# A change to a kernel

A Trainium2 kernel in Tile. Each change is traced through the code before it is run; then its result is given, and at the end why.

## The inputs

From the reference program:

~~~python
D_MODEL = 2048
BATCH = 1
SEQ = 256
DEPTH = 1
DEC_BATCH = 8
DEC_SEQ = 8
PAST_LEN = 1024
PAGE_SIZE = 128
D_MIX = D_MODEL
D_HEAD_ATT = 64
D_ATT = D_MIX // 4
H_ATT = D_ATT // D_HEAD_ATT
Q_BLOCK = 128
D_SSD = D_MIX // 2
P_SSD = 64
H_SSD = D_SSD // P_SSD
G_SSD = 2
E_SSD = H_SSD // G_SSD
N_SSD = 128
SSD_CONV_W = 4
SSD_CONV_DIM = D_SSD + 2 * G_SSD * N_SSD
SSD_CHUNK = 128
C_CONF = D_MIX - D_ATT - D_SSD
CONF_W = 31
D_FF = 128 * ((8 * D_MODEL // 3 + 127) // 128)
FFN_CONV_W = 3
D_IN = 3 * D_ATT + D_SSD + SSD_CONV_DIM + H_SSD + 2 * C_CONF
EPS = 1e-6
kernel_name = "hybrid_stickbreak_ssd_conformer_step"
_first_inputs = setup_inputs
_narrow_inputs = setup_inputs
~~~

The reference program's inputs, by name, type and shape:

~~~text
x_prompt: float32 [1, 256, 2048]
x_sample: float32 [8, 8, 2048]
cache_k: float32 [1, 80, 128, 8, 64]
cache_v: float32 [1, 80, 128, 8, 64]
state_ssm: float32 [1, 8, 16, 64, 128]
state_ssd_conv: float32 [1, 8, 3, 1536]
state_conf_conv: float32 [1, 8, 30, 512]
state_ffn_conv: float32 [1, 8, 2, 5504]
page_table: int32 [8, 8]
norm_mix_g: float32 [1, 2048]
w_in: float32 [1, 2048, 5136]
att_logit_bias: float32 [1, 8]
att_norm_g: float32 [1, 512]
ssd_conv_w: float32 [1, 4, 1536]
ssd_conv_b: float32 [1, 1536]
ssd_dt_bias: float32 [1, 16]
ssd_a_log: float32 [1, 16]
ssd_d: float32 [1, 16]
ssd_norm_g: float32 [1, 1024]
conf_conv_w: float32 [1, 31, 512]
conf_conv_b: float32 [1, 512]
conf_ln_g: float32 [1, 512]
conf_ln_b: float32 [1, 512]
w_out: float32 [1, 2048, 2048]
norm_ffn_g: float32 [1, 2048]
w_up: float32 [1, 2048, 11008]
ffn_conv_w: float32 [1, 3, 5504]
ffn_conv_b: float32 [1, 5504]
w_down: float32 [1, 5504, 2048]
norm_final_g: float32 [2048]
~~~

## The kernel

This version passes the check below. Parts that the changes do not touch are left out, as marked.

~~~python
from contextlib import ExitStack
import numpy as np
import concourse.bass as bass
import concourse.bacc as bacc
import concourse.tile as tile
from concourse import mybir
from concourse.bass_utils import run_bass_kernel_spmd
F32 = mybir.dt.float32
F32R = mybir.dt.float32r
I32 = mybir.dt.int32
U32 = mybir.dt.uint32
AF = mybir.ActivationFunctionType
ALU = mybir.AluOpType
PSUM = bass.MemoryType.PSUM
P = 128
NT = 320
NS = 64
DM = 2048
KC = 16
FC = 43
EPS = 1e-6
NEG = -32768.0
RSQ0 = float(0x5F3759DF)
PAGES = 8
POOL = 80
RAWB, HIB, KVB = 4, 3, 2
GRP = [3, 8, 8, 8, 8, 8]
TT = [(0, 64), (64, 128), (192, 128)]
COLS = [("gffn", 16), ("gfin", 16), ("gatt", 4), ("sw", 48), ("sb", 12), ("sd", 8),
        ("gssd", 8), ("cw", 124), ("cb", 4), ("clg", 4), ("clb", 4), ("fw", 129), ("fb", 43),
        ("abias", 8), ("arow", 1), ("dtb", 16), ("alog", 16)]
COFF = {}
# ... lines 33 to 36 left out
NCOL = _o
def body(ctx, tc, a):
    nc = tc.nc
    V, S, T, G, D = nc.vector, nc.scalar, nc.tensor, nc.gpsimd, nc.sync
    def pool(name, bufs=1, space=None):
        if space is None:
            return ctx.enter_context(tc.tile_pool(name=name, bufs=bufs))
        return ctx.enter_context(tc.tile_pool(name=name, bufs=bufs, space=space))
    cp = pool("cp")
# ... lines 46 to 50 left out
    ones = cp.tile([P, P], F32, name="ones")
    nc.vector.memset(ones, 1.0)
    uid = [0]
    def nm(s):
        uid[0] += 1
        return f"{s}{uid[0]}"
    def mm(out, lhsT, rhs, start=False, stop=False):
        T.matmul(out, lhsT, rhs, start=start, stop=stop, skip_group_check=True)
    def tt(e, out, x, y, op):
        e.tensor_tensor(out=out, in0=x, in1=y, op=op)
    def stt(e, out, x, s, y, op0, op1):
        if e is G:
            assert op0 == ALU.mult and s == 1.0
            return tt(e, out, x, y, op1)
        e.scalar_tensor_tensor(out=out, in0=x, scalar=s, in1=y, op0=op0, op1=op1)
    def ts(e, out, x, s1, op0, s2=None, op1=None):
        if op1 is None:
            e.tensor_scalar(out, x, s1, None, op0=op0)
        else:
            e.tensor_scalar(out, x, s1, s2, op0=op0, op1=op1)
    def act(out, x, f, bias=0.0, scale=1.0):
        S.activation(out, x, f, bias=bias, scale=scale)
    def f32(x):
        return x.bitcast(F32)
    with tc.high_priority():
        warm = psx.tile([P, 512], F32, tag="mx", name="warm")
        for i in range(20):
            mm(warm[:, 0:P], ones, ones, start=True, stop=True)
    def t10(name, dt=F32):
        return big.tile([P, 8, NT], dt, tag="T10", name=name, bufs=8)
    x0 = [t10("x0a"), t10("x0b")]
    gm = cp.tile([P, KC], F32, name="gm")
    with tc.high_priority():
        D.dma_start(out=gm, in_=a["gm"])
    def xload(c, n):
        with tc.high_priority():
            D.dma_start(out=x0[c // 8][:, c % 8:c % 8 + n, :], in_=a["x"][:, c:c + n, :])
    xload(0, 2)
    cols = cp.tile([P, NCOL], F32, name="cols")
    def col(n, i=0, w=1):
        o = COFF[n][0]
        return cols[:, o + i:o + i + w]
    def wgran(src, nk, e=V):
        with tc.high_priority():
            raw = wp.tile([P, 1024], F32, tag="raw", name=nm("raw"), bufs=RAWB)
            lo = wp.tile([P, 1024], F32R, tag="lo", name=nm("lo"), bufs=HIB)
            hi = wp.tile([P, 1024], F32R, tag="hi", name=nm("hi"), bufs=HIB)
            n = nk * P
            D.dma_start(out=raw[:, :n], in_=src)
            act(hi[:, :n], raw[:, :n], AF.Copy)
            tt(e, lo[:, :n], raw[:, :n], f32(hi[:, :n]), ALU.subtract)
        return hi, lo, nk
    gens, done = [], []
    def spawn(g):
        gens.append(g)
        return g
    now = [0]
    def tick():
        now[0] += 1
        for g in list(gens):
            try:
                next(g)
            except StopIteration:
                gens.remove(g)
    def drain(*gs):
        while any(g in gens for g in gs):
            tick()
    def part(ps, gran, xh, xl, first, last):
        hi, lo, nk = gran
        for k in range(nk):
            h = hi[:, k * P:(k + 1) * P]
            l = lo[:, k * P:(k + 1) * P]
            mm(ps, h, xh[:, k, :], start=(first and k == 0))
            mm(ps, h, xl[:, k, :])
            mm(ps, l, xh[:, k, :], stop=(last and k == nk - 1))
            if k in (3, 7):
                tick()
    def mains(ps, parts):
        for i, (g, xh, xl) in enumerate(parts):
            part(ps, g, xh, xl, i == 0, i == len(parts) - 1)
    def pmain():
        return psm.tile([P, NT], F32, tag="mm", name=nm("mm"))
    def pmix(n=512):
        return psx.tile([P, n], F32, tag="mx", name=nm("mx"))
    def pav():
        return psx.tile([P, 512], F32, tag="av", name=nm("av"), bufs=2)
    def t320(n="t"):
        return rot.tile([P, NT], F32, tag="t320", name=nm(n), bufs=4)
    def rsq(ps, n, d, tag, wide=None):
# ... lines 140 to 142 left out
        else:
            v = rot.tile([P, n], F32, tag="rs_v" + tag, name=nm("v"))
            ri = rot.tile([P, n], I32, tag="rs_r" + tag, name=nm("r"))
            q = rot.tile([P, n], F32, tag="rs_q" + tag, name=nm("q"))
            r = ri.bitcast(F32)
        ts(V, v, ps, 1.0 / d, ALU.mult, EPS, ALU.add)
        V.tensor_scalar(ri, v.bitcast(I32), 1, None, op0=ALU.arith_shift_right)
        ts(V, ri, ri, -1.0, ALU.mult, RSQ0, ALU.add)
        for _ in range(3):
            tt(V, q, r, r, ALU.mult)
            stt(V, q, q, -0.5, v, ALU.mult, ALU.mult)
            stt(V, r, q, 1.5, r, ALU.add, ALU.mult)
        return r
    TS3 = [0, 64, 192]
    def tok_sum(ps, sq, start, stop):
        for i, t0 in enumerate(TS3):
            mm(ps[:, i:i + 1], sq[:, t0:t0 + P], one1, start=(start and i == 0), stop=stop)
    def tok_bcast(ps, r):
        for i, (t0, n) in enumerate(TT):
            mm(ps[:, t0:t0 + n], r[:, i:i + 1].to_broadcast([P, P]), ident[:, :n], start=(i == 0), stop=(i == 2))
    def c2(t, c):
        return t[c // 8][:, c % 8]
    def rms_sum(acc, n=1):
        ps = pmix()
        tok_sum(ps, acc, True, True)
        return rsq(ps[:, 0:3], 3, DM * n, "1")
    def rms_rows(r):
        pb = pmix()
        tok_bcast(pb, r)
        rb = rot.tile([P, NT], F32, tag="rb1", name=nm("rb"))
        V.tensor_copy(rb, pb[:, :NT])
        return rb
    xh = [t10("xha", F32R), t10("xhb", F32R)]
    xl = [t10("xla", F32R), t10("xlb", F32R)]
    def xsplit(c, n):
        with tc.high_priority():
            for c in range(c, c + n):
                act(c2(xh, c), c2(x0, c), AF.Copy, scale=gm[:, c:c + 1])
                stt(V, c2(xl, c), c2(x0, c), gm[:, c:c + 1], f32(c2(xh, c)), ALU.mult, ALU.subtract)
    xsplit(0, 2)
    first = [wgran(a["w_in"][0, 0], 8)]
# ... lines 184 to 196 left out
    it_i = cp.tile([P, P], I32, tag="scr", name="it_i", bufs=1)
    G.iota(it_i, [[1, P]], base=0, channel_multiplier=0)
    itf = cp.tile([P, P], F32, name="itf")
    G.tensor_copy(itf, it_i)
    ip_i = cp.tile([P, 1], I32, name="ip_i")
    G.iota(ip_i, [[0, 1]], base=0, channel_multiplier=1)
    ipf = cp.tile([P, 1], F32, name="ipf")
    G.tensor_copy(ipf, ip_i)
    ident = cp.tile([P, P], F32, name="ident")
    ts(G, ident, itf, ipf, ALU.is_equal)
    identr = cp.tile([P, P], F32R, name="identr")
    ts(G, identr, itf, ipf, ALU.is_equal)
    triU = cp.tile([P, P], F32, name="triU")
    ts(G, triU, itf, ipf, ALU.is_ge)
    triS = cp.tile([P, P], F32, name="triS")
    ts(G, triS, itf, ipf, ALU.is_lt)
    mkP = cp.tile([P, P], F32R, name="mkP")
    ts(G, mkP, itf, ipf, ALU.is_ge, NEG, ALU.mult)
    mkD = cp.tile([P, P], F32R, name="mkD")
    ts(G, mkD, itf, ipf, ALU.is_lt, NEG, ALU.mult)
    one1 = ones[:, 0:1]
    zero1 = cp.tile([P, 1], F32, name="zero1")
    V.memset(zero1, 0.0)
    blk2 = cp.tile([P, 32], F32, name="blk2")
    G.memset(blk2, 0.0)
    ts(G, blk2[:, 1:2], ipf, 64.0, ALU.is_ge)
    ts(G, blk2[:, 0:1], ipf, 64.0, ALU.is_lt)
    seqi = cp.tile([P, 1], I32, name="seqi")
    V.tensor_scalar(seqi, ip_i, 63, 3, op0=ALU.bitwise_and, op1=ALU.arith_shift_right)
    seqf = cp.tile([P, 1], F32, name="seqf")
    G.tensor_copy(seqf, seqi)
    smask2 = cp.tile([P, 8], F32, name="smask2")
    ts(G, smask2, itf[:, :8], seqf, ALU.is_equal)
    smask = smask2[:NS]
    same = cp.tile([NS, 8, 8], F32, name="same")
    G.tensor_copy(same, smask.unsqueeze(2).to_broadcast([NS, 8, 8]))
    samef = same.rearrange("p a b -> p (a b)")
    triU8 = cp.tile([NS, NS], F32, name="triU8")
    tt(G, triU8, triU[:NS, :NS], samef, ALU.mult)
    triS8 = cp.tile([NS, NS], F32, name="triS8")
    tt(G, triS8, triS[:NS, :NS], samef, ALU.mult)
    mk8 = cp.tile([P, NS], F32R, name="mk8")
    ts(G, mk8, itf[:, :NS], 0.0, ALU.mult)
    ts(G, mk8[:NS], triU8, 1.0, ALU.subtract, -NEG, ALU.mult)
    qi = cp.tile([P, 1], I32, name="qi")
    V.tensor_scalar(qi, ip_i, 7, None, op0=ALU.bitwise_and)
    qf = cp.tile([P, 1], F32, name="qf")
    G.tensor_copy(qf, qi)
    mkS = cp.tile([P, 8], F32, name="mkS")
    ts(G, mkS, itf[:, 0:8], qf, ALU.is_ge, NEG, ALU.mult)
    mod32 = cp.tile([P, 1], I32, name="mod32")
    V.tensor_scalar(mod32, ip_i, 31, None, op0=ALU.bitwise_and)
    modf = cp.tile([P, 1], F32, name="modf")
    G.tensor_copy(modf, mod32)
    sel16 = cp.tile([P, 16], F32, name="sel16")
    ts(G, sel16, itf[:, 0:16], modf, ALU.is_equal)
    onesr = cp.tile([P, P], F32R, name="onesr")
    half = cp.tile([P, P], F32R, name="half")
    hm2 = cp.tile([P, 8], F32, name="hm2")
    par_i = cp.tile([P, 2], I32, name="par_i")
    parf = cp.tile([P, 2], F32, name="parf")
    def g_ssdconst():
        ts(G, onesr, itf, 0.0, ALU.mult, 1.0, ALU.add)
        V.tensor_scalar(par_i[:, 0:1], ip_i, 1, None, op0=ALU.bitwise_and)
        V.tensor_scalar(par_i[:, 1:2], ip_i, 31, 1, op0=ALU.bitwise_and, op1=ALU.arith_shift_right)
        G.tensor_copy(parf, par_i)
        yield
        ts(G, half, itf, 64.0, ALU.is_ge, parf[:, 0:1], ALU.is_equal)
        ts(G, hm2, itf[:, :8], parf[:, 1:2], ALU.is_equal)
    blkT = cp.tile([P, 512], F32, name="blkT")
    def g_blkT():
        hd_i = blkT.bitcast(I32)
        G.iota(hd_i.rearrange("p (a b d) -> p a b d", a=4, b=2), [[32, 4], [1, 2], [0, 64]], base=0, channel_multiplier=0)
        yield
        V.tensor_copy(blkT, hd_i)
        ts(V, blkT, blkT, ipf, ALU.is_equal)
    wdt = cp.tile([P, KC, 32], F32, tag="scr", name="wdt", bufs=1)
    D.dma_start(out=wdt, in_=a["w_dt"])
    D.dma_start(out=cols, in_=a["cols"])
    tt(G, wdt, wdt, gm.unsqueeze(2).to_broadcast([P, KC, 32]), ALU.mult)
    pt = cp.tile([1, 64], I32, name="pt")
    D.dma_start(out=pt, in_=a["pt"])
    sst = cp.tile([P, 12, 8, 3], F32, name="sst")
    D.dma_start(out=sst, in_=a["sst"])
    sso = cp.tile([P, 12, 27], F32, name="sso")
    pq = pmix()
    def g_dtmm():
        for q in range(4):
            for j in range(4):
                k = 4 * q + j
                mm(pq[32 * j:32 * j + 32, :NT], wdt[:, k], c2(x0, k), start=(q == 0), stop=(q == 3))
            yield
    def s8(v):
        return v.rearrange("p (s t) -> p s t", s=8)
    def win(b):
        g0, g1 = [wgran(a["w_in"][b, kh], 8) for kh in range(2)]
        ps = pmain()
        mains(ps, [(g0, xh[0], xl[0]), (g1, xh[1], xl[1])])
        return ps
    def split(hi, lo, ch, src):
        act(hi[:, ch], src, AF.Copy)
        tt(V, lo[:, ch], src, f32(hi[:, ch]), ALU.subtract)
    def small(n, w=48):
        return rot.tile([P, w], F32, name=n)
    dt_, da, nacs, dec = (small(n) for n in ("dt_", "da", "nacs", "dec"))
    etp, ets = small("etp", 16), small("ets", 128)
    fac = small("fac", 16)
    acsr = rot.tile([P, NT], F32R, name="acsr")
    def g_dt():
# ... lines 306 to 308 left out
        pdt = pmix()
        for i, t0 in enumerate(TS3):
            mm(pdt[:, 16 * i:16 * i + 16], dq[:, t0:t0 + P], sel16, start=(i == 0), stop=True)
        yield
        dx, de, ds2, dp, ea = (small(n) for n in ("dx", "de", "ds2", "dp", "ea"))
        for i in range(3):
            stt(V, dx[:, 16 * i:16 * i + 16], pdt[:, 16 * i:16 * i + 16], rt[:, i:i + 1], col("dtb", 0, 16), ALU.mult, ALU.add)
        act(de, dx, AF.Abs)
        act(de, de, AF.Exp, scale=-1.0)
        ts(V, dp, de, 2.0, ALU.add)
        V.reciprocal(dp, dp)
# ... lines 320 to 322 left out
        for k in (15, 13, 11, 9, 7, 5, 3):
            stt(V, dp, dp, 1.0 / k, ds2, ALU.add, ALU.mult)
        stt(V, dp, dp, 1.0, de, ALU.add, ALU.mult)
        ts(V, dx, dx, 0.0, ALU.max)
        stt(V, dt_, dp, 2.0, dx, ALU.mult, ALU.add)
        act(ea[:, 0:16], col("alog", 0, 16), AF.Exp)
        for i in range(3):
            o = slice(16 * i, 16 * i + 16)
            stt(V, da[:, o], dt_[:, o], -1.0, ea[:, 0:16], ALU.mult, ALU.mult)
        dax = t320("dax")[:, 0:144]
        V.memset(dax, 0.0)
# ... lines 334 to 336 left out
        am = cp.tile([NS, 8, 16], F32, tag="scr", name="am", bufs=1)
        V.tensor_copy(am, smask.unsqueeze(2).to_broadcast([NS, 8, 16]))
        tt(V, am, am, da[:NS, 0:16].unsqueeze(1).to_broadcast([NS, 8, 16]), ALU.mult)
        for _ in range(3):
            yield
        ps = pmix()
        mm(ps[:, 96:112], ones, da[:, 32:48], start=True)
        mm(ps[:NS, 0:16], triU8, da[:NS, 0:16])
        mm(ps[:NS, 48:64], triS8, da[:NS, 0:16])
        for i in (1, 2):
            o = slice(16 * i, 16 * i + 16)
            mm(ps[:, 16 * i:16 * i + 16], triU, da[:, o])
            mm(ps[:, 48 + 16 * i:64 + 16 * i], triS, da[:, o])
        mm(ps[:, 112:240], ones[:NS], am, stop=True)
        yield
        for (r, o) in ((slice(0, NS), slice(0, 16)), (slice(0, P), slice(16, 48))):
            ts(V, nacs[r, o], ps[r, o], -1.0, ALU.mult)
            act(dec[r, o], ps[r, 48 + o.start:48 + o.stop], AF.Exp)
        act(etp, ps[:, 96:112], AF.Exp)
        act(ets, ps[:, 112:240], AF.Exp)
        tt(V, fac[:NS], dt_[:NS, 0:16], dec[:NS, 0:16], ALU.mult)
        ps = pmix()
        for i, (t0, n) in enumerate(TT):
            mm(ps[:48, t0:t0 + n], d3[:n, i], triU8 if i == 0 else triU, start=(i == 0), stop=(i == 2))
        yield
        ah = rot.tile([P, NT], F32R, tag="t320", name="ah", bufs=4)[:48]
        act(ah, ps[:48, :NT], AF.Copy)
        ts(G, acsr, itf[:, 0:1].to_broadcast([P, NT]), 0.0, ALU.mult)
        act(acsr[:32], ps[:32, :NT], AF.Copy)
        tt(V, acsr[32:48], ps[32:48, :NT], f32(ah[32:]), ALU.subtract)
    actx = ExitStack()
    ap = actx.enter_context(tc.tile_pool(name="ap", bufs=1))
# ... lines 369 to 371 left out
    qpad = ap.tile([P, 4, 8, 32], F32, name="qpad")
    vtok = ap.tile([P, 3, 512], F32, name="vtok")
    wTm = ap.tile([P, 8, P], F32, name="wTm")
    G.memset(wTm[NS:], 0.0)
    ws = [ap.tile([P, NS], F32, name=f"ws{i}") for i in range(2)]
    arow = col("arow")
    nrow = ap.tile([P, 1], F32, name="nrow")
    ts(V, nrow, arow, -1.0, ALU.mult)
    nab = ap.tile([P, 8], F32, name="nab")
    ts(V, nab, col("abias", 0, 8), -1.0, ALU.mult)
    selfp = ap.tile([P, 8, 9], F32, name="selfp")
    V.memset(selfp, 1.0)
    car = ap.tile([P, 4], F32, name="car")
    cpair = ap.tile([P, 4], F32, name="cpair")
    rsel = ap.tile([P, 2], F32, name="rsel")
    ts(G, rsel[:, 1:2], modf, 16.0, ALU.is_ge)
    ts(G, rsel[:, 0:1], modf, 16.0, ALU.is_lt)
    def t384(tag):
        return ap.tile([P, 384], F32, tag=tag, name=nm(tag), bufs={"m": 5, "w": 3}[tag])
    def g_v(c, vch):
        yield
        D.dma_start(out=a["o_v"][:, c], in_=vch)
        pt3 = pmix()
        for i, t0 in enumerate(TS3):
            T.transpose(pt3[:, i * P:(i + 1) * P], vch[:, t0:t0 + P], ident)
        yield
        S.copy(vtok[:, :, c * P:(c + 1) * P], pt3[:, 0:3 * P].rearrange("p (i d) -> p i d", i=3))
    def keep(z, n, nb):
        m = t384("m")[:, 0:n]
        act(m, z, AF.Sigmoid, bias=nb, scale=-1.0)
        return m
    def take(z, n, b):
        w = t384("w")[:, 0:n]
        act(w, z, AF.Sigmoid, bias=b)
        return w
    def later(cum, m, n, init):
        V.tensor_tensor_scan(out=cum[:, ::-1], data0=m[:, ::-1], data1=zero1.to_broadcast([P, n]), initial=init,
                             op0=ALU.mult, op1=ALU.add)
    gv, g_s = [], []
    def g_self():
        zs = pmix()[:, 0:NS]
        for c in range(4):
            r = slice(32 * c, 32 * c + 32)
            for s in range(8):
                mm(zs[r, 8 * s:8 * s + 8], qpad[:, c, s], kT[:, c, 8 * s:8 * s + 8], start=(s == 0), stop=True)
            yield
        zm, mm_ = ws
        tt(V, s8(zm), s8(zs), mkS.unsqueeze(1).to_broadcast([P, 8, 8]), ALU.add)
        act(mm_, zm, AF.Sigmoid, bias=nrow, scale=-1.0)
        act(zm, zm, AF.Sigmoid, bias=arow)
        yield
        for s in range(8):
            later(selfp[:, s, 0:8], mm_[:, 8 * s:8 * s + 8], 8, 1.0)
        sv = selfp.rearrange("p (r e) k -> p r e k", e=2)
        tt(V, cpair, sv[:, :, 0, 0], rsel[:, 0:1].to_broadcast([P, 4]), ALU.mult)
        stt(V, cpair, sv[:, :, 1, 0], rsel[:, 1:2], cpair, ALU.mult, ALU.add)
        done.append("self")
        tt(V, s8(zm), s8(zm), selfp[:, :, 1:9], ALU.mult)
        for _ in range(2):
# ... lines 431 to 433 left out
        yield
        tt(V, wTm[:NS], tp[:NS, 0:P].unsqueeze(1).to_broadcast([NS, 8, P]), smask.unsqueeze(2).to_broadcast([NS, 8, P]), ALU.mult)
    pos = {}
    def pages(pr, hf, after=None):
        pu = pt[0:1].rearrange("p (s g) -> p s g", s=8)[:, 2 * pr:2 * pr + 2, 2 * hf:2 * hf + 2]
        if after is not None:
            q = ap.tile([1, 2, 2], I32, tag="pu", name=nm("pu"), bufs=2)
            V.scalar_tensor_tensor(out=q, in0=after[0:1, 0:4].bitcast(I32).rearrange("p (s g) -> p s g", s=2), scalar=0, in1=pu,
                                   op0=ALU.bitwise_and, op1=ALU.bitwise_or)
            pu = q
        with tc.high_priority(offset=10 ** 7):
            return [D.value_load(pu[0:1, e, j:j + 1], min_val=0, max_val=POOL - 1) for e in range(2) for j in range(2)]
    def load(regs):
        t = ap.tile([P, 4, 1024], F32, tag="kv", name=nm("kv"), bufs=KVB)
        with tc.high_priority(offset=10 ** 7):
            for j, r in enumerate(regs):
                D.dma_start(out=t[:, j], in_=a["ckv"][bass.ds(r, 1)].rearrange("a p n -> (a p) n"))
        return t
    def worker(prs, t0, lag, cyc):
        units = [(pr, hf) for pr in prs for hf in (3, 2, 1, 0)]
        kv = load(pages(*units[0]))
        def until(t):
            while now[0] < t:
                yield
        for n, (pr, hf) in enumerate(units):
            gr = pr // 2
            if gr not in pos:
                pos[gr] = pav()
            po = [pos[gr][:, (2 * (pr % 2) + e) * P:(2 * (pr % 2) + e + 1) * P] for e in range(2)]
            yield from until(t0 + cyc * n if n else t0 - 5)
            z = pmix()[:, 0:256]
            for e in range(2):
                for c in range(4):
                    mm(z[32 * c:32 * c + 32, :], qpad[:, c, 2 * pr + e], kv[:, 2 * e:2 * e + 2, c * P:(c + 1) * P], start=(e == 0), stop=(e == 1))
            yield
            m = keep(z, 256, nrow)
# ... lines 470 to 474 left out
            if hf == 3:
                carry = cpair[:, pr:pr + 1]
            cum = ap.tile([P, 386], F32, tag="cum", name=nm("cum"), bufs=2)
            later(cum[:, 0:256], m, 256, carry)
            V.tensor_copy(cum[:, 256:257], carry)
            tt(V, w, w, cum[:, 1:257], ALU.mult)
            carry = car[:, pr:pr + 1]
            V.tensor_copy(carry, cum[:, 0:1])
            yield from until(t0 + cyc * n + lag - 2)
            tp = pmix()[:, 0:256]
            for j in range(2):
# ... lines 486 to 488 left out
            S.copy(wT, tp)
            yield from until(t0 + cyc * n + lag)
            for e in range(2):
                for j in range(2):
                    for c in range(4):
                        mm(po[e][32 * c:32 * c + 32, :], wT[:, j * P + 32 * c:j * P + 32 * c + 32], kv[:, 2 * e + j, 512 + c * P:512 + (c + 1) * P],
                           start=(hf == 3 and e == 0 and j == 0 and pr % 2 == 0), stop=(hf == 0 and j == 1))
            if n + 1 < len(units):
                kv = load(regs)
# ... lines 498 to 522 left out
    def g_prompt(c):
# ... lines 524 to 538 left out
        for m, w in mw:
            cum = ap.tile([P, 386], F32, tag="cum", name=nm("cum"), bufs=2)
# ... lines 541 to 567 left out
        for _ in range(2):
            yield
        S.copy(att[:, c, NS:], pv[:, 0:2 * P])
    def g_prompts():
        for c in range(4):
            yield from g_prompt(c)
        done.append("prompts")
# ... lines 575 to 578 left out
        for _ in range(2):
# ... lines 580 to 584 left out
        for _ in range(3):
# ... lines 586 to 592 left out
    def g_attnorm_p():
        while "prompts" not in done:
            yield
        for _ in range(28):
            yield
        b = slice(NS, NT)
        sq = [t384("m")[:, 0:256] for _ in range(4)]
        for c in range(4):
            act(sq[c], att[:, c, b], AF.Square)
        for _ in range(4):
# ... lines 603 to 610 left out
        V.tensor_scalar(ri, v.bitcast(I32), 1, None, op0=ALU.arith_shift_right)
        ts(V, ri, ri, -1.0, ALU.mult, RSQ0, ALU.add)
        for _ in range(3):
            for _ in range(2):
                yield
            tt(V, q, r, r, ALU.mult)
            stt(V, q, q, -0.5, v, ALU.mult, ALU.mult)
            stt(V, r, q, 1.5, r, ALU.add, ALU.mult)
        for _ in range(5):
            yield
        for c in range(4):
            pb = pmix()
            mm(pb[:, :256], blkT[:, c * P:(c + 1) * P], r, start=True, stop=True)
            for _ in range(2):
                yield
            stt(V, att[:, c, b], att[:, c, b], col("gatt", c), pb[:, :256], ALU.mult, ALU.mult)
        done.append("attp")
    def g_att():
        g_s.append(spawn(g_self()))
        gp = spawn(g_prompts())
        spawn(g_attnorm_p())
        wk = [spawn(worker([0, 2], 35, 7, 13)), spawn(worker([1, 3], 42, 6, 13))]
        while gp in gens or any(w in gens for w in wk) or any(g in gens for g in gf):
            yield
        while "attp" not in done:
            yield
        done.append("att")
        yield from g_attnorm()
# ... lines 639 to 645 left out
    def g_sqmm():
        yield
        for q in range(4):
            for j in range(4):
                k = 4 * q + j
                mm(psq[32 * j:32 * j + 32, :NT], ones[:, 0:32], c2(sqt, k), start=(q == 0), stop=(q == 3))
            yield
# ... lines 653 to 657 left out
    def early(b, mid=None):
        ps = pmix()[:, :NT]
        part(ps, wgran(a["w_in"][b, 0], 8), xh[0], xl[0], True, False)
        r = mid() if mid else None
        part(ps, wgran(a["w_in"][b, 1], 8), xh[1], xl[1], False, True)
        kps.append(ps)
        return r
    def x_sum():
        s = t320("sqs")
        V.tensor_copy(s, psq[:, :NT])
        return rms_sum(s, 32)
    rt = early(4, x_sum)
    rb = early(5, lambda: rms_rows(rt))
    for c in range(4):
        with tc.high_priority():
            stt(V, qT[:, c], kps[c], 0.125, rb, ALU.mult, ALU.mult)
        for h in range(2):
            r = slice(64 * h, 64 * h + 64)
            for e in range(2):
                V.tensor_copy(qpad[r, c].rearrange("p (s e) k -> p s e k", e=2)[:, :, e, 16 * e + 8 * h:16 * e + 8 * h + 8],
# ... lines 678 to 693 left out
    def g_conv():
        for c in range(4):
# ... lines 696 to 698 left out
            uh = rot.tile([P, 40, 38], F32, tag="uh", name=nm("uh"), bufs=1)
# ... lines 700 to 708 left out
            for k in range(31):
                wk = col("cw", c * 31 + k)
                uk = uh[:, :, k:k + 8]
                if k == 0:
                    act(acc, uk, AF.Identity, bias=col("cb", c), scale=wk)
                else:
                    stt(V, acc, uk, wk, acc, ALU.mult, ALU.add)
                if k % 3 != 2:
                    yield
    def g_confnorm(cg):
# ... lines 719 to 730 left out
        for c in range(4):
            stt(V, ca[:, c], pb[:, :NT], -1.0 / 512, ca[:, c], ALU.mult, ALU.add)
            act(sg[:, c], ca[:, c], AF.Square)
            if c == 1:
# ... lines 735 to 737 left out
        for _ in range(2):
# ... lines 739 to 742 left out
        for _ in range(2):
# ... lines 744 to 749 left out
        for c in range(4):
            tt(V, ca[:, c], ca[:, c], pb[:, :NT], ALU.mult)
            act(sg[:, c], ca[:, c], AF.Sigmoid, bias=col("clb", c), scale=col("clg", c))
            ts(V, ca[:, c], ca[:, c], col("clg", c), ALU.mult, col("clb", c), ALU.add)
            tt(G, mixF[:, 4 + c], ca[:, c], sg[:, c], ALU.mult)
            yield
        for _ in range(2):
# ... lines 757 to 761 left out
    def glu(c):
        ps = win(28 + c)
        with tc.high_priority():
            tt(V, sg[:, c], ps, rb, ALU.mult)
        act(sg[:, c], sg[:, c], AF.Sigmoid)
        ps = win(24 + c)
        u1 = t320("u1")
        with tc.high_priority():
            tt(V, u1, ps, rb, ALU.mult)
        tt(V, up[:, c, 30:286], u1[:, NS:], sg[:, c, NS:], ALU.mult)
        tt(V, us[:, c], s8(u1[:, :NS]), s8(sg[:, c, :NS]), ALU.mult)
        uready.append(c)
# ... lines 774 to 789 left out
    bc4 = rot.tile([P, 4, NT], F32, name="bc4")
    def xs(j):
        return xs8[:, j] if j < 8 else bc4[:, j - 8]
    pres = [rot.tile([P, 40, 11], F32, name=f"pre{i}") for i in range(2)]
    for pr in pres:
        G.memset(pr[:, 8, 0:3], 0.0)
    def g_xbc(j, pre):
        S.copy(pre[:, 9:40, 0:3], pre[:, 8:39, 8:11])
# ... lines 798 to 801 left out
        for k in range(4):
            wk = col("sw", j * 4 + k)
            if k == 0:
                act(av, pre[:, :, 0:8], AF.Identity, bias=col("sb", j), scale=wk)
            else:
                stt(V, av, pre[:, :, k:k + 8], wk, av, ALU.mult, ALU.add)
        for _ in range(2):
            yield
        sgx = t320("sgx")
        act(sgx, ac, AF.Sigmoid)
        yield
        tt(G, xs(j), ac, sgx, ALU.mult)
    xg_ = []
    def xbc(j, n):
        pre = pres[n % 2]
        G.tensor_copy(pre[:, 0:8, 0:3], sst[:, j])
        ps = win(12 + n)
        with tc.high_priority():
            tt(V, pre[:, :, 3:11], ps.rearrange("p (g t) -> p g t", t=8), rb.rearrange("p (g t) -> p g t", t=8), ALU.mult)
        xg_.append(spawn(g_xbc(j, pre)))
# ... lines 822 to 825 left out
    def g_ssd():
        while "att" not in done or gdt in gens or any(g in gens for g in xg_):
            yield
        D.dma_start(out=a["o_sc"], in_=sso)
        actx.close()
        xb = rot.tile([P, 40, 38], F32, tag="uh", name="xb", bufs=1).rearrange("p a b -> p (a b)")
        xS.extend([xb[:, 0:512], xb[:, 512:1024]])
        bS = xb[:, 1024:1280].rearrange("p (g n) -> p g n", g=2)
        spx["bS"] = bS
        sctx = ExitStack()
        spx["ctx"] = sctx
        sp_ = sctx.enter_context(tc.tile_pool(name="sp", bufs=1))
        Y = sp_.tile([P, 8, NT], F32, name="Y")
        spx["Y"] = Y
        btok = sp_.tile([P, 2, 256], F32, name="btok")
        cbm = [sp_.tile([NS, 2, NS], F32, name="cbm0"), sp_.tile([P, 2, P], F32, name="cbm1"), sp_.tile([P, 2, P], F32, name="cbm2")]
        def rows(t0, n, m, k, e=G):
            R = sp_.tile([P, 512], F32R, tag="R", name=nm("R"), bufs=2)
            tt(e, R.rearrange("p (h l) -> p h l", h=k), acsr[:, t0:t0 + n].bitcast(F32).unsqueeze(1).to_broadcast([P, k, n]),
               m.unsqueeze(2).to_broadcast([P, k, n]), ALU.mult)
            return R
        for g in range(2):
            ptb = pmix()
            for i, t0 in enumerate(TS3):
                T.transpose(ptb[:, i * P:(i + 1) * P], xs(8 + g)[:, t0:t0 + P], ident)
            pcb = pmix()
            for i in (1, 2, 0):
                t0, n = TT[i]
                mm(pcb[:, i * P:i * P + n], xs(8 + g)[:, t0:t0 + P], xs(10 + g)[:, t0:t0 + n], start=(i == 1), stop=True)
            yield
            S.copy(btok[:, :, g * P:(g + 1) * P], ptb[:, P:3 * P].rearrange("p (i d) -> p i d", i=2))
            V.tensor_copy(bS[:NS, g], ptb[:NS, 0:P])
            D.dma_start(out=bS[NS:, g], in_=bS[:NS, g])
            V.tensor_copy(cbm[0][:, g], pcb[:NS, 0:NS])
            V.tensor_copy(cbm[1][:, g], pcb[:, P:2 * P])
            V.tensor_copy(cbm[2][:, g], pcb[:, 2 * P:3 * P])
        xf, xd, S0 = {}, {}, {}
        def heads(v):
            return v.rearrange("p (h d) -> p h d", h=8)
        def over64(v, n):
            return v.unsqueeze(2).to_broadcast([n, 8, 64])
        def tokmajor(i, g):
            t0, n = TT[i]
            f = sp_.tile([P, 512], F32, tag="xf", name=f"xf{i}_{g}", bufs=6)
            if i:
                d = sp_.tile([P, 512], F32, tag="xd", name=f"xd{i}_{g}", bufs=3)
            p4 = pmix()
            for c in range(4):
                T.transpose(p4[:, c * P:(c + 1) * P], xs(4 * g + c)[:, t0:t0 + P], ident)
            h8 = slice(16 * i + 8 * g, 16 * i + 8 * g + 8)
            for _ in range(2):
                yield
# ... lines 878 to 882 left out
            else:
                tt(G, heads(d[:n]), heads(f[:n]), over64(dec[:n, h8], n), ALU.mult)
            xf[i, g], xd[i, g] = f, d
        def prompt_state(g):
            yield from tokmajor(1, g)
            yield from tokmajor(2, g)
            yield
            S0[g] = sp_.tile([P, 512], F32, tag="S0", name=f"S0_{g}", bufs=2)
            ps = pmix()
            mm(ps, btok[:, 0, g * P:(g + 1) * P], xd[1, g], start=True, stop=True)
            for _ in range(2):
                yield
            S.copy(S0[g], ps)
            spawn(last_state(g))
        def last_state(g):
            so = sp_.tile([P, 512], F32, tag="xd", name=nm("so"), bufs=3)
            tt(G, heads(so), heads(S0[g]), over64(etp[:, 8 * g:8 * g + 8], P), ALU.mult)
            ps = pmix()
            mm(ps, btok[:, 1, g * P:(g + 1) * P], xd[2, g], start=True, stop=True)
            yield
            tt(V, so, so, ps, ALU.add)
            for _ in range(2):
                yield
            D.dma_start(out=a["o_sp"][:, 512 * g:512 * g + 512], in_=so)
            done.append(f"o{g}")
        def quad(qd):
            g = qd // 2
            py = pav()
            for i in (1, 2):
                t0, n = TT[i]
                R = rows(t0, n, sel16[:, 4 * qd:4 * qd + 4], 4)
                for _ in range(2):
                    yield
                pr = pmix()
                mm(pr, onesr, R, start=True)
                yield
                if i == 2:
                    ce = sp_.tile([P, 4, P], F32, tag="E", name=nm("ce"), bufs=4)
                    act(ce, pr, AF.Exp)
                    tt(G, ce, ce, xs(10 + g)[:, t0:t0 + n].unsqueeze(1).to_broadcast([P, 4, P]), ALU.mult)
                mm(pr, identr, mkD.unsqueeze(1).to_broadcast([P, 4, P]), stop=True)
                E = sp_.tile([P, 4, P], F32, tag="E", name=nm("E"), bufs=4)
                for h in range(4):
                    hh = 16 * i + 4 * qd + h
                    act(E[:, h], pr[:, h * P:(h + 1) * P], AF.Exp, bias=nacs[:, hh:hh + 1])
                tt(V, E, E, cbm[i][:, g].unsqueeze(1).to_broadcast([P, 4, P]), ALU.mult)
                for _ in range(3):
                    yield
                for h in range(4):
                    r = slice(64 * (h % 2), 64 * (h % 2) + 64)
                    o = py[r, 256 * (h // 2) + P * (i - 1):256 * (h // 2) + P * i]
                    hl = 4 * (qd % 2) + h
                    hp = slice(hl * 64, hl * 64 + 64)
                    mm(o, xf[i, g][:, hp], E[:, h], start=(i == 1 and h < 2), stop=(i == 1))
                if i == 2:
                    for h in range(4):
                        r = slice(64 * (h % 2), 64 * (h % 2) + 64)
                        o = py[r, 256 * (h // 2) + P:256 * (h // 2) + 2 * P]
                        hl = 4 * (qd % 2) + h
                        mm(o, S0[g][:, hl * 64:hl * 64 + 64], ce[:, h], stop=True)
            yield
            for c in range(2):
                j = 2 * qd + c
                stt(V, Y[:, j, NS:], xs(j)[:, NS:], col("sd", j), py[:, 256 * c:256 * c + 256], ALU.mult, ALU.add)
        ee = sp_.tile([P, 512], F32, name="ee")
        ey = sp_.tile([P, 512], F32, name="ey")
        def states(g, b):
            hs = []
            for jj in range(4):
                h0 = sp_.tile([P, 512], F32, tag="h0", name=nm("h0"), bufs=4)
                with tc.high_priority():
                    D.dma_start(out=h0, in_=a["h0"][g, 4 * b + jj])
                hs.append(h0)
            return hs
        def sample_group(g):
            hs = states(g, 0)
            yield from tokmajor(0, g)
            R = rows(0, NS, sel16[:, 8 * g:8 * g + 8], 8)
            for _ in range(3):
                yield
            pr = pmix()
            mm(pr, onesr, R, start=True)
            mm(pr, identr, mk8.unsqueeze(1).to_broadcast([P, 8, NS]), stop=True)
            yield
            E = sp_.tile([P, 4, P], F32, tag="E", name=nm("E"), bufs=4)
            Ev = E.rearrange("p a b -> p (a b)")
            for h in range(8):
                act(Ev[:NS, h * NS:(h + 1) * NS], pr[:NS, h * NS:(h + 1) * NS], AF.Exp, bias=nacs[:NS, 8 * g + h:8 * g + h + 1])
            E8 = Ev[:NS].rearrange("p (h l) -> p h l", h=8)
            tt(V, E8, E8, cbm[0][:, g].unsqueeze(1).to_broadcast([NS, 8, NS]), ALU.mult)
            for _ in range(2):
                yield
            pd = pmix()
            for h in range(8):
                r = slice(64 * (h % 2), 64 * (h % 2) + 64)
                mm(pd[r, (h // 2) * NS:(h // 2 + 1) * NS], xf[0, g][:NS, h * 64:h * 64 + 64], E8[:, h], start=(h < 2), stop=True)
            og = slice(256 * g, 256 * g + 256)
            yield
            S.copy(ey[:, og], pd[:, 0:256])
            for b in range(2):
                po = pav()
                for jj in range(4):
                    s0 = 8 * (4 * b + jj)
                    mm(po[32 * jj:32 * jj + 32], xs(10 + g)[:, s0:s0 + 32], hs[jj], start=True, stop=True)
                if b == 0:
                    hs = states(g, 1)
                yield
                yo = sp_.tile([P, 4, P], F32, tag="E", name=nm("yo"), bufs=4).rearrange("p a b -> p (a b)")
                S.copy(yo, po)
                yield
                tp = pmix()
                for j in range(4):
                    T.transpose(tp[:, j * P:(j + 1) * P], yo[:, j * P:(j + 1) * P], ident)
                yield
                ev = ee[:, og].rearrange("p (j s q) -> p j s q", j=4, s=8)[:, :, 4 * b:4 * b + 4]
                tt(V, ev, ev, tp.rearrange("p (j s x q) -> p j s x q", j=4, s=4, x=4)[:, :, :, 0], ALU.mult)
            tt(V, ey[:, og], ey[:, og], ee[:, og], ALU.add)
            for c in range(4):
                j = 4 * g + c
                stt(V, Y[:, j, :NS], xs(j)[:, :NS], col("sd", j), ey[:, j * NS:(j + 1) * NS], ALU.mult, ALU.add)
        R = rows(0, NS, hm2, 8, V)
        for _ in range(2):
            yield
        pe = pmix()
        mm(pe, half, R, start=True, stop=True)
        yield
        act(ee, pe, AF.Exp)
        def w1(g):
            for _ in range(10 * g):
                yield
            yield from prompt_state(g)
            yield from quad(2 * g)
            yield from quad(2 * g + 1)
            done.append(f"q{g}")
        def w2():
            for g in range(2):
                yield from sample_group(g)
                done.append(f"s{g}")
# ... lines 1021 to 1026 left out
    def zfin(j, ps):
        with tc.high_priority():
            tt(V, sz[:, j], ps, rb, ALU.mult)
# ... lines 1030 to 1038 left out
    for c in range(8):
        tt(V, mixAl[:, c], mixF[:, c], f32(mixAh[:, c]), ALU.subtract)
    for j in (6, 7):
        part(pz[j - 6], wgran(a["w_in"][32 + j, 1], 8), xh[1], xl[1], False, True)
        zfin(j, pz[j - 6])
    def g_silu():
        for j in range(8):
            sgz = t320("sgz")
            act(sgz, sz[:, j], AF.Sigmoid)
            tt(G, sz[:, j], sz[:, j], sgz, ALU.mult)
            yield
# ... lines 1050 to 1052 left out
    def g_ynorm(g):
        while f"q{g}" not in done or f"s{g}" not in done or gz in gens:
            yield
        Y = spx["Y"]
# ... lines 1057 to 1072 left out
        for _ in range(3):
# ... lines 1074 to 1077 left out
        for c in range(4):
            j = 4 * g + c
            stt(V, sz[:, j], Y[:, j], col("gssd", j), pb[:, :NT], ALU.mult, ALU.mult)
            split(mixY[g][:, 0:4], mixY[g][:, 4:8], c, sz[:, j])
    gy = [spawn(g_ynorm(g)) for g in range(2)]
# ... lines 1083 to 1101 left out
    fp = fctx.enter_context(tc.tile_pool(name="fp", bufs=1))
    h2h = [fp.tile([P, 8, NT], F32R, name=f"h2h{i}") for i in range(2)]
    h2l = [t10("h2la", F32R), t10("h2lb", F32R)]
    acc2 = t320("acc2")
    fst = fp.tile([P, FC, 8, 2], F32, name="fst")
    for oc in range(KC):
# ... lines 1108 to 1113 left out
        with tc.high_priority():
            tt(V, xo, xo, ps, ALU.add)
            act(c2(h2h, oc), xo, AF.Copy, scale=col("gffn", oc))
            stt(V, c2(h2l, oc), xo, col("gffn", oc), f32(c2(h2h, oc)), ALU.mult, ALU.subtract)
        sq = t320("sq")
        act(sq, xo, AF.Square)
# ... lines 1120 to 1124 left out
    fso = fp.tile([P, FC, 18], F32, name="fso")
    gpre = [fp.tile([P, 338], F32, name=f"gpre{i}") for i in range(3)]
    for pr in gpre:
        G.memset(pr[:, 80:82], 0.0)
    def upm(b, mid=None):
        grans = [wgran(a["w_up"][b, kh], 8) for kh in range(2)]
        ps = pmain()
        part(ps, grans[0], h2h[0], h2l[0], True, False)
        if mid:
            mid()
        part(ps, grans[1], h2h[1], h2l[1], False, True)
        return ps
    pre1 = []
    def upc(f, ab, i):
# ... lines 1139 to 1151 left out
        ac = fp.tile([P, NT], F32, tag="fac", name=nm("fac"), bufs=3)
        av = s8(ac[:, :NS])
        for k in range(3):
            wk = col("fw", f * 3 + k)
            if k == 0:
                act(ac[:, NS:], pre[:, 80:336], AF.Identity, bias=col("fb", f), scale=wk)
                act(av, pv[:, :, 0:8], AF.Identity, bias=col("fb", f), scale=wk)
            else:
                stt(V, ac[:, NS:], pre[:, 80 + k:336 + k], wk, ac[:, NS:], ALU.mult, ALU.add)
                stt(V, av, pv[:, :, k:k + 8], wk, av, ALU.mult, ALU.add)
        act(ac, ac, AF.Silu)
        tt(G, ac, ac, rb2, ALU.mult)
        ps = pre1.pop() if pre1 else upm(FC + f)
        av_ = fp.tile([P, NT], F32, tag="fav", name=nm("fav"), bufs=2)
        with tc.high_priority():
            tt(V, av_, ac, ps, ALU.mult)
            act(ab[0][:, i], av_, AF.Copy)
            tt(V, ab[1][:, i], av_, f32(ab[0][:, i]), ALU.subtract)
    acc3 = t320("acc3")
    tail = []
    def g_state():
        for g in range(2):
            for k in range(2):
                ss = [2 * k, 4 + 2 * k, 2 * k + 1, 5 + 2 * k]
                bm = fp.tile([P, P], F32, tag="bm", name=nm("bm"), bufs=2)
                hs = []
                for i, s in enumerate(ss):
                    r = slice(32 * i, 32 * i + 32)
                    ts(G, bm[r], spx["bS"][r, g], smask2[r, s:s + 1], ALU.mult)
                    h0 = fp.tile([P, 512], F32, tag="h0", name=nm("h0"), bufs=6)
                    tc.keep_in_program_order(D.dma_start(out=h0, in_=a["h0"][g, s]))
                    tt(G, h0.rearrange("p (h d) -> p h d", h=8), h0.rearrange("p (h d) -> p h d", h=8),
                       ets[:, 16 * s + 8 * g:16 * s + 8 * g + 8].unsqueeze(2).to_broadcast([P, 8, 64]), ALU.mult)
                    hs.append(h0)
                    for _ in range(3):
                        yield
                pss = [pmix() for _ in ss]
                for i in range(4):
                    r = slice(32 * i, 32 * i + 32)
                    mm(pss[i], bm[r], xS[g][r], start=True, stop=True)
                yield
# ... lines 1193 to 1222 left out
    for gi, nf in enumerate(GRP):
        ab = [t10(f"abh{gi}", F32R), t10(f"abl{gi}", F32R)]
        for i in range(nf):
            upc(f, ab, i)
            f += 1
            if f == 2:
                spawn(g_state())
            if prev is not None and ((gi < 5 and i == 0) or (gi == 5 and i == nf - 1)):
                down(*prev)
                prev = None
# ... lines 1233 to 1258 left out
OUTS = [("o_y", (P, KC, NT)), ("o_k", (P, 4, NT)), ("o_v", (P, 4, NT)), ("o_sp", (P, 1024)), ("o_ss", (2, 8, P, 512)),
        ("o_sc", (P, 12, 27)), ("o_cp", (P, 4, 30)), ("o_cs", (P, 4, 8, 30)), ("o_fc", (P, FC, 18))]
def chan(v):
    v = np.asarray(v)
    n = v.shape[-1] // P
    return np.moveaxis(v.reshape(v.shape[:-1] + (n, P)), -1, 0)
def blocks(w, kh):
    k, n = w.shape
    return np.ascontiguousarray(w.reshape(kh, k // kh // P, P, n // P, P).transpose(3, 0, 2, 1, 4)).reshape(n // P, kh, P, -1)
def kernel(**inputs):
    i = {k: np.asarray(v) for k, v in inputs.items()}
    A = {}
# ... lines 1271 to 1291 left out
    def cw(v):
        return chan(v).transpose(0, 2, 1).reshape(P, -1)
    def row(v):
        return np.broadcast_to(v.reshape(1, -1), (P, v.size))
# ... lines 1296 to 1304 left out
    A = {k: np.ascontiguousarray(v) for k, v in A.items()}
    nc = bacc.Bacc("TRN2", target_bir_lowering=False, num_devices=1, dynamic_dma_scratch_size=1024)
    aps = {}
    for n, v in A.items():
        aps[n] = nc.dram_tensor("in_" + n, v.shape, mybir.dt.from_np(v.dtype), kind="ExternalInput").ap()
    for n, s in OUTS:
        aps[n] = nc.dram_tensor(n, s, F32, kind="ExternalOutput").ap()
# ... lines 1312 to 1315 left out
    def toks(o, n):
        t = np.asarray(o).transpose(2, 1, 0).reshape(NT, n)
        return np.ascontiguousarray(t[NS:]), np.ascontiguousarray(t[:NS])
    yp, ys = toks(r["o_y"], DM)
    kp, ks = toks(r["o_k"], 512)
    vp, vs = toks(r["o_v"], 512)
    def rows(o):
        o = np.asarray(o)
        return np.ascontiguousarray(np.moveaxis(o, 0, -1))
# ... lines 1325 to 1340 left out
~~~

## The check

Each version is built for the chip and then run in the instruction-level simulator with its race detector on. The run must end, and the outputs must be finite and agree with the reference within bounds. A version can fail by a data race, a semaphore race, a deadlock, NaN or inf, wrong values, a read of memory that it has not written, or a refusal by the build. The simulator fills memory that was never written with NaN and refuses most reads of bytes that still belong to an earlier tile. Tile gives a tile its slot at its first write; tiles of one tag take their slots in the order in which the code first writes them, while other ready work may be reordered; a deadlock over slots is found when the kernel is built. The race detector takes semaphore waits and drains, with what follows from them, as order. Queue order serves between TensorE's matmuls and transposes, except in the row-tile case below; on another engine it does not order a compute instruction's write after an earlier compute instruction's read, whatever the distance. It also counts as data races, when nothing orders them, two engines on one PSUM bank and 32-partition quadrant, reads included; two matmuls from different row tiles of one tiling mode into one bank and quadrant; and two Pool instructions in which different Q7 cores both read or both write the same 16 partitions, the cores being counted from each operand's start partition. A wait on an engine's compute instruction covers its earlier compute instructions. Most reads of SBUF or PSUM bytes last written under another tensor's name are refused, padding included.

## Change 1, to the kernel above

~~~diff
--- before.py
+++ after.py
@@ -212,8 +212,6 @@
     ts(G, triS, itf, ipf, ALU.is_lt)
     mkP = cp.tile([P, P], F32R, name="mkP")
     ts(G, mkP, itf, ipf, ALU.is_ge, NEG, ALU.mult)
-    mkD = cp.tile([P, P], F32R, name="mkD")
-    ts(G, mkD, itf, ipf, ALU.is_lt, NEG, ALU.mult)
     one1 = ones[:, 0:1]
     zero1 = cp.tile([P, 1], F32, name="zero1")
     V.memset(zero1, 0.0)
@@ -235,9 +233,6 @@
     tt(G, triU8, triU[:NS, :NS], samef, ALU.mult)
     triS8 = cp.tile([NS, NS], F32, name="triS8")
     tt(G, triS8, triS[:NS, :NS], samef, ALU.mult)
-    mk8 = cp.tile([P, NS], F32R, name="mk8")
-    ts(G, mk8, itf[:, :NS], 0.0, ALU.mult)
-    ts(G, mk8[:NS], triU8, 1.0, ALU.subtract, -NEG, ALU.mult)
     qi = cp.tile([P, 1], I32, name="qi")
     V.tensor_scalar(qi, ip_i, 7, None, op0=ALU.bitwise_and)
     qf = cp.tile([P, 1], F32, name="qf")
@@ -250,6 +245,8 @@
     G.tensor_copy(modf, mod32)
     sel16 = cp.tile([P, 16], F32, name="sel16")
     ts(G, sel16, itf[:, 0:16], modf, ALU.is_equal)
+    sel16r = cp.tile([P, 16], F32R, name="sel16r")
+    ts(G, sel16r, itf[:, 0:16], modf, ALU.is_equal)
     onesr = cp.tile([P, P], F32R, name="onesr")
     half = cp.tile([P, P], F32R, name="half")
     hm2 = cp.tile([P, 8], F32, name="hm2")
@@ -838,7 +835,8 @@
         Y = sp_.tile([P, 8, NT], F32, name="Y")
         spx["Y"] = Y
         btok = sp_.tile([P, 2, 256], F32, name="btok")
-        cbm = [sp_.tile([NS, 2, NS], F32, name="cbm0"), sp_.tile([P, 2, P], F32, name="cbm1"), sp_.tile([P, 2, P], F32, name="cbm2")]
+        cbm0 = sp_.tile([NS, 2, NS], F32, name="cbm0")
+        cbm = sp_.tile([P, 2, 2, P], F32, name="cbm")
         def rows(t0, n, m, k, e=G):
             R = sp_.tile([P, 512], F32R, tag="R", name=nm("R"), bufs=2)
             tt(e, R.rearrange("p (h l) -> p h l", h=k), acsr[:, t0:t0 + n].bitcast(F32).unsqueeze(1).to_broadcast([P, k, n]),
@@ -856,9 +854,8 @@
             S.copy(btok[:, :, g * P:(g + 1) * P], ptb[:, P:3 * P].rearrange("p (i d) -> p i d", i=2))
             V.tensor_copy(bS[:NS, g], ptb[:NS, 0:P])
             D.dma_start(out=bS[NS:, g], in_=bS[:NS, g])
-            V.tensor_copy(cbm[0][:, g], pcb[:NS, 0:NS])
-            V.tensor_copy(cbm[1][:, g], pcb[:, P:2 * P])
-            V.tensor_copy(cbm[2][:, g], pcb[:, 2 * P:3 * P])
+            tt(V, cbm0[:, g], pcb[:NS, 0:NS], triU8, ALU.mult)
+            tt(V, cbm[:, g], pcb[:, P:3 * P].rearrange("p (i l) -> p i l", i=2), triU.unsqueeze(1).to_broadcast([P, 2, P]), ALU.mult)
         xf, xd, S0 = {}, {}, {}
         def heads(v):
             return v.rearrange("p (h d) -> p h d", h=8)
@@ -908,38 +905,35 @@
         def quad(qd):
             g = qd // 2
             py = pav()
-            for i in (1, 2):
-                t0, n = TT[i]
-                R = rows(t0, n, sel16[:, 4 * qd:4 * qd + 4], 4)
-                for _ in range(2):
-                    yield
+            ce = sp_.tile([P, 4, P], F32, tag="E", name=nm("ce"), bufs=4)
+            for c in range(2):
                 pr = pmix()
-                mm(pr, onesr, R, start=True)
-                yield
-                if i == 2:
-                    ce = sp_.tile([P, 4, P], F32, tag="E", name=nm("ce"), bufs=4)
-                    act(ce, pr, AF.Exp)
-                    tt(G, ce, ce, xs(10 + g)[:, t0:t0 + n].unsqueeze(1).to_broadcast([P, 4, P]), ALU.mult)
-                mm(pr, identr, mkD.unsqueeze(1).to_broadcast([P, 4, P]), stop=True)
+                for h in range(2):
+                    hd = 4 * qd + 2 * c + h
+                    mm(pr[:, 256 * h:256 * h + 256], sel16r[:, hd:hd + 1].to_broadcast([P, P]), acsr[:, NS:], start=(h == 0), stop=(h == 1))
+                yield
+                act(ce[:, 2 * c:2 * c + 2], pr.rearrange("p (h i l) -> p h i l", h=2, i=2)[:, :, 1], AF.Exp)
+                tt(G, ce[:, 2 * c:2 * c + 2], ce[:, 2 * c:2 * c + 2], xs(10 + g)[:, NS + P:].unsqueeze(1).to_broadcast([P, 2, P]), ALU.mult)
                 E = sp_.tile([P, 4, P], F32, tag="E", name=nm("E"), bufs=4)
-                for h in range(4):
-                    hh = 16 * i + 4 * qd + h
-                    act(E[:, h], pr[:, h * P:(h + 1) * P], AF.Exp, bias=nacs[:, hh:hh + 1])
-                tt(V, E, E, cbm[i][:, g].unsqueeze(1).to_broadcast([P, 4, P]), ALU.mult)
+                for h in range(2):
+                    for i in (1, 2):
+                        hh = 16 * i + 4 * qd + 2 * c + h
+                        k = 2 * h + i - 1
+                        act(E[:, k], pr[:, k * P:(k + 1) * P], AF.Exp, bias=nacs[:, hh:hh + 1])
+                E2 = E.rearrange("p (h i) l -> p h (i l)", h=2)
+                stt(V, E2, E2, 1.0, cbm[:, g].rearrange("p i l -> p (i l)").unsqueeze(1).to_broadcast([P, 2, 2 * P]), ALU.min, ALU.mult)
                 for _ in range(3):
                     yield
-                for h in range(4):
-                    r = slice(64 * (h % 2), 64 * (h % 2) + 64)
-                    o = py[r, 256 * (h // 2) + P * (i - 1):256 * (h // 2) + P * i]
-                    hl = 4 * (qd % 2) + h
-                    hp = slice(hl * 64, hl * 64 + 64)
-                    mm(o, xf[i, g][:, hp], E[:, h], start=(i == 1 and h < 2), stop=(i == 1))
-                if i == 2:
-                    for h in range(4):
-                        r = slice(64 * (h % 2), 64 * (h % 2) + 64)
-                        o = py[r, 256 * (h // 2) + P:256 * (h // 2) + 2 * P]
-                        hl = 4 * (qd % 2) + h
-                        mm(o, S0[g][:, hl * 64:hl * 64 + 64], ce[:, h], stop=True)
+                for i in (1, 2):
+                    for h in range(2):
+                        r = slice(64 * h, 64 * h + 64)
+                        hl = 4 * (qd % 2) + 2 * c + h
+                        mm(py[r, 256 * c + P * (i - 1):256 * c + P * i], xf[i, g][:, hl * 64:hl * 64 + 64], E[:, 2 * h + i - 1],
+                           start=(i == 1 and c == 0), stop=(i == 1))
+                for h in range(2):
+                    r = slice(64 * h, 64 * h + 64)
+                    hl = 4 * (qd % 2) + 2 * c + h
+                    mm(py[r, 256 * c + P:256 * c + 2 * P], S0[g][:, hl * 64:hl * 64 + 64], ce[:, 2 * c + h], stop=True)
             yield
             for c in range(2):
                 j = 2 * qd + c
@@ -961,15 +955,14 @@
             for _ in range(3):
                 yield
             pr = pmix()
-            mm(pr, onesr, R, start=True)
-            mm(pr, identr, mk8.unsqueeze(1).to_broadcast([P, 8, NS]), stop=True)
+            mm(pr, onesr, R, start=True, stop=True)
             yield
             E = sp_.tile([P, 4, P], F32, tag="E", name=nm("E"), bufs=4)
             Ev = E.rearrange("p a b -> p (a b)")
             for h in range(8):
                 act(Ev[:NS, h * NS:(h + 1) * NS], pr[:NS, h * NS:(h + 1) * NS], AF.Exp, bias=nacs[:NS, 8 * g + h:8 * g + h + 1])
             E8 = Ev[:NS].rearrange("p (h l) -> p h l", h=8)
-            tt(V, E8, E8, cbm[0][:, g].unsqueeze(1).to_broadcast([NS, 8, NS]), ALU.mult)
+            stt(V, E8, E8, 1.0, cbm0[:, g].unsqueeze(1).to_broadcast([NS, 8, NS]), ALU.min, ALU.mult)
             for _ in range(2):
                 yield
             pd = pmix()
~~~

### Trace

1. The diff, hunk by hunk.
- Hunk 1 removes `mkD`, the F32R tile holding `NEG` where the column is below the partition.
- Hunk 2 removes `mk8`, the sample mask tile.
- Hunk 3 adds `sel16r`, [128, 16] F32R in `cp`, written on GpSimd.
- Hunk 4 replaces the list `cbm` by `cbm0` [64, 2, 64] and `cbm` [128, 2, 2, 128] in `sp_`.
- Hunk 5 fills them on VectorE from `pcb` times `triU8` or `triU`.
- Hunk 6 rewrites `quad`: a loop over head pairs `c`, `pr` (tag `mx`) straight from `acsr`, no mask matmul, a clamp by `ALU.min`, new indices into `E`, `ce` (tag `E`) and `py` (tag `av`).
- Hunk 7 drops the `mk8` matmul in `sample_group` and applies the same clamp.

2. Removed names. The printed uses of `mkD` and `mk8` are the two mask matmuls, and both go with the diff. `g_prompt` and others are partly left out. The waits that go: the read of `pr` for `ce` before the mask matmul, and the Exp of `E` after it. Now both Exps only read a finished `pr`, in ScalarE queue order.

3. `sel16r`. It is 64 bytes per partition, against 768 freed. `ts(G, sel16r, itf[:, 0:16], modf, ALU.is_equal)` writes all 16 columns on all 128 partitions, with every operand starting at partition 0, so each Q7 core keeps its own 16 partitions, as in its neighbour `sel16`. Column `hd` is 1 at partitions `hd`, `hd+32`, `hd+64`, `hd+96`.

4. `cbm`. Size: 512 + 2048 bytes, equal to the old 512 + 1024 + 1024. `tt(V, cbm[:, g], pcb[:, P:3 * P]..., triU...)` has one PSUM input and one SBUF input, output [128, 2, 128]. Columns 128..383 of `pcb` are written for i = 1, 2, and `pcb[:NS, 0:NS]` for i = 0. Both g = 0 and g = 1 are written before the workers start. `triU` is 1 where column l >= partition s, so `cbm` is exactly 0 where l < s.

5. Does the new `pr` hold the right sums? For qd = 0, c = 0: hd = 0, 1 into columns 0..255 and 256..511; for qd = 3, c = 1: hd = 14, 15. The tile is 512 fp32, one bank. `acsr` is zeroed on all partitions by `ts(G, acsr, ..., 0.0, ALU.mult)`, then rows 0..31 and 32..47 are written, so the contraction adds the high part (row hd) to the remainder (row hd+32); rows 64 and up give 0. `d3` is left out. `acsr[:, NS:]` is 256 wide: chunk 1, then chunk 2. `start=(h == 0)` clears the bank's bits on four quadrants; h = 1 finds them clear and overwrites. Both operands are F32R; a step-0 stationary operand appears in `tok_bcast` in F32 only, and the Trainium skill does not say whether it is legal in float32r. This stays open as a small build risk.

6. Indices. Block k = 2h + i − 1 matches the layout (h, i, l): h = 0 gives k = 0, 1 and h = 1 gives k = 2, 3. hh for qd = 0, c = 0 is 16, 32, 17, 33; the last is 32 + 12 + 2 + 1 = 47, inside 48. `ce` reads `[:, :, 1]`, the chunk 2 sums, which are at most 0, so its Exp lies in (0, 1]. `xs(10 + g)[:, NS + P:]` is tokens 192..319, which is `TT[2]`.

7. `py` flags. For c = 0, i = 1, h = 0 and h = 1 carry `start`, on partitions 0..63 and 64..127: disjoint quadrants. The Trainium skill, "PSUM — Partial Sum Buffer", states that a first matmul clears bits per bank and written quadrants, and that later groups on other columns overwrite. So columns 128..255 (i = 2) overwrite, the `S0` matmul adds, and c = 1 repeats this at 256..511 with no new `start`. All have K = 128 from partition 0, one row tile. Head `hl` = 4(qd % 2) + 2c + h lands in chunk j = 2qd + c, half h, as the final `stt` expects.

8. Slots of tag `E`, 4 buffers. A `quad` holds `ce` across both c and one `E` at a time; `E` of c = 0 is freed by its matmuls. Two `w1` workers and `sample_group` could want 2 + 2 + 1 = 5. Does that lock? Slots go in write order, and an `E` frees once its four `xf` matmuls run, which need no further `E` slot. With two `ce` held, two slots still rotate. A lock needs a cycle through `av` (2 buffers), and the spawn lines are left out. The old code also peaked at two per `quad`, but only at i = 2. A deadlock is possible, not shown.

9. The exponent. `act(E[:, k], pr[...], AF.Exp, bias=nacs[:, hh:hh + 1])` computes exp(acs[l] − acs[s]). `da` is −dt·exp(alog), negative, so acs falls along the chunk. For l >= s the argument is at most 0. For l < s it is positive: the sum of dt·A over tokens l+1..s, up to 127 tokens. The old code added −32768 there before the Exp, giving 0. Now nothing bounds it.

10. Does it overflow? fp32 exp passes the largest finite value near an argument of 88.7. At l = 0, s = 127 this needs a mean dt·A above 88.7 / 127, about 0.70, in any of 16 heads. The values of `alog` and `dtb` are not printed. A softplus of an input near 0 is 0.69; with A up to 16, a mean dt of 0.044 suffices. With 16 heads and two chunks, at least one head reaching this is more likely than not. Then the activation writes +inf into `E`.

11. What follows the inf? `stt(V, E2, E2, 1.0, cbm..., ALU.min, ALU.mult)` takes min(inf, 1) = 1, times the zero in `cbm`, giving 0. No NaN arises, and the matmuls see finite values. Yet the inf is stored in SBUF by ScalarE and read by VectorE before the clamp, so it turns up on the way. The Trainium skill, "ScalarE: Activation LUTs", gives +inf for an input of +inf and does not say what Exp returns for a large finite argument.

12. `sample_group`. `pr` is now one matmul with `start` and `stop`. Sums run over 8 tokens per sequence; cross-sequence and upper entries reach at most 8·dt·A, so overflow needs dt·A above 11 and is far less likely. `cbm0` carries `triU8`, which zeroes them, and the clamp leaves causal entries unchanged up to rounding at l = s.

13. Weighing. Indices, PSUM flags, shapes and writers all close. A refusal over the broadcast F32R operand or a slot deadlock would come first, at build, but neither follows from the printed lines. The unmasked Exp in `quad` does not depend on the schedule, only on the data, and the range of a 127-token decay sum makes overflow probable. A pass needs either small decay or tolerance of an inf that the `ALU.min` line removes. The forecast is an inf in `E` at the new activation in `quad`.

Verdict before the run: it produces NaN or inf (chance of passing: 40 in 100).

### Result

The version produced NaN or inf.

~~~text
NonfiniteError: dt.float32@mx562_5074_set+256:[[512, 128], [1, 128]]_acted has 233 nonfinite elements, 1.422119140625%
~~~

## Trying a fix

Steps 9 and 10 found it. In the message, 233 of 128 × 128 values are nonfinite, 1.4221%; `+256` in the 512-column `mx562` is block k = 2, h = 1, i = 1. The clamp must precede Exp, in `sample_group` too.

~~~diff
--- before.py
+++ after.py
@@ -920,7 +920,8 @@
                         hh = 16 * i + 4 * qd + 2 * c + h
                         k = 2 * h + i - 1
-                        act(E[:, k], pr[:, k * P:(k + 1) * P], AF.Exp, bias=nacs[:, hh:hh + 1])
+                        ts(V, E[:, k], pr[:, k * P:(k + 1) * P], nacs[:, hh:hh + 1], ALU.add, 0.0, ALU.min)
+                act(E, E, AF.Exp)
                 E2 = E.rearrange("p (h i) l -> p h (i l)", h=2)
-                stt(V, E2, E2, 1.0, cbm[:, g].rearrange("p i l -> p (i l)").unsqueeze(1).to_broadcast([P, 2, 2 * P]), ALU.min, ALU.mult)
+                tt(V, E2, E2, cbm[:, g].rearrange("p i l -> p (i l)").unsqueeze(1).to_broadcast([P, 2, 2 * P]), ALU.mult)
                 for _ in range(3):
                     yield
@@ -961,7 +962,8 @@
             Ev = E.rearrange("p a b -> p (a b)")
             for h in range(8):
-                act(Ev[:NS, h * NS:(h + 1) * NS], pr[:NS, h * NS:(h + 1) * NS], AF.Exp, bias=nacs[:NS, 8 * g + h:8 * g + h + 1])
+                ts(V, Ev[:NS, h * NS:(h + 1) * NS], pr[:NS, h * NS:(h + 1) * NS], nacs[:NS, 8 * g + h:8 * g + h + 1], ALU.add, 0.0, ALU.min)
+            act(Ev[:NS], Ev[:NS], AF.Exp)
             E8 = Ev[:NS].rearrange("p (h l) -> p h l", h=8)
-            stt(V, E8, E8, 1.0, cbm0[:, g].unsqueeze(1).to_broadcast([NS, 8, NS]), ALU.min, ALU.mult)
+            tt(V, E8, E8, cbm0[:, g].unsqueeze(1).to_broadcast([NS, 8, NS]), ALU.mult)
             for _ in range(2):
                 yield
~~~

Every argument of these Exps is now at most 0, so no result exceeds 1, and causal entries keep their values up to rounding. `cbm` and `cbm0` still zero the rest. No tile is added. VectorE now reads `pr` beside the ScalarE read for `ce`, which Tile orders within the bank. The build has already accepted the float32r broadcast and the slots; a wrong value in later heads, hidden by the stop, is the remaining risk. Chance of passing: 87 in 100.

The patched version passed the check.

The run confirms the patch as a whole: the overflow is cured, because no argument of the patched Exps is above 0, though the version was not run on a chip. It gives up the bias inside the activation and the clamp fused with the multiply, so each of these Exps now waits for VectorE. The `sample_group` hunk was not tested alone, and the failing run showed no overflow there, so that the clamp must precede the Exp there too is not shown.

## Why change 1 failed

The rule that decides comes from the message: a nonfinite activation result stops the run, even where a later instruction, here the `ALU.min` and the zeros of `cbm`, would remove it. In the kernel before the change, `mm(pr, identr, mkD.unsqueeze(1).to_broadcast([P, 4, P]), stop=True)` added `NEG` to the masked entries ahead of the Exp.

On a chip (not run), if Exp gave +inf there, min(inf, 1) times 0 would by arithmetic give 0. The Trainium skill, "ScalarE: Activation LUTs", gives +inf for an input of +inf; here the arguments are large but finite, so harm is unsettled; likely only the checker objects.

The trace in hindsight. The forecast was right. Steps 9 to 11 decided it. Step 10 guessed at the unprinted `alog` and `dtb`; the result confirms the overflow. Step 5 rested on the left-out `d3`, step 8 on the left-out spawn lines. The build took the broadcast F32R operand and found no slot deadlock, which settles both doubts; the patched version keeps both constructs. Step 12 held an overflow in `sample_group` to be far less likely; the failing run, whose message points to `quad`, does not settle it, and the patched version clamps there too.

To carry over. When a causal mask moves from before an Exp to after it, and the arguments on the masked entries can grow large enough to overflow, bound them before the Exp; a clamp after the Exp leaves an inf on the way, while a clamp on the argument prevents it.
